# A change to a kernel

A Trainium2 kernel in raw Bass. Each change is traced through the code before it is run; then its result is given, and at the end why.

## The inputs

From the reference program:

~~~python
D_MODEL = 1024
BATCH = 1
SEQ = 1024
DEPTH = 1
GRID_W = 64
CTX_LEN = 256
CHUNK = 128
GMLP_HEADS = 4
GMLP_W = D_MODEL // 2
GMLP_DH = GMLP_W // GMLP_HEADS
MLSTM_HEADS = 4
MLSTM_W = D_MODEL // 2
MLSTM_DH = MLSTM_W // MLSTM_HEADS
D_MIX = GMLP_W + MLSTM_W
CONV_W = 3
N_EXPERTS = 16
EC_FACTOR = 2
D_EXPERT = 2 * D_MODEL
EPS = 1e-6
U_COL = 0
VG_COL = GMLP_W
Q_COL = 2 * GMLP_W
O_COL = Q_COL + MLSTM_W
K_COL = O_COL + MLSTM_W
PROJ_W = K_COL + 2 * MLSTM_W + 4 * MLSTM_HEADS
kernel_name = 'hybrid_gmlp_mlstm_expert_choice_dit_block'
_drawn_inputs = setup_inputs
def setup_inputs(seed: int = 0) -> dict:
    key = jax.random.key(seed)
    ks = jax.random.split(key, 22)
    nrm = lambda k, shape, s: jax.random.normal(k, shape, jnp.float32) * s
    f_bias = jnp.linspace(3.0, 6.0, MLSTM_HEADS, dtype=jnp.float32)
    return {
        'x': nrm(ks[0], (BATCH, SEQ, D_MODEL), 1.0),
        'c': nrm(ks[1], (BATCH, D_MODEL), 1.0),
        'ctx': nrm(ks[2], (BATCH, CTX_LEN, D_MODEL), 1.0),
        'c_ctx': nrm(ks[3], (D_MODEL,), 1.0),
        'w_mod': nrm(ks[4], (DEPTH, D_MODEL, 6 * D_MODEL), 0.5 * D_MODEL ** -0.5),
        'b_mod': nrm(ks[5], (DEPTH, 6 * D_MODEL), 0.02),
        'norm_mix_g': 1.0 + nrm(ks[6], (DEPTH, D_MODEL), 0.02),
        'w_in': nrm(ks[7], (DEPTH, D_MODEL, PROJ_W), D_MODEL ** -0.5),
        'conv_q': nrm(ks[8], (DEPTH, CONV_W, MLSTM_W), CONV_W ** -0.5),
        'conv_k': nrm(ks[9], (DEPTH, CONV_W, MLSTM_W), CONV_W ** -0.5),
        'b_igate': nrm(ks[10], (DEPTH, 2, MLSTM_HEADS), 0.1),
        'b_fgate': f_bias + nrm(ks[11], (DEPTH, 2, MLSTM_HEADS), 0.1),
        'gmlp_ws': nrm(ks[12], (DEPTH, GMLP_HEADS, CHUNK, CHUNK), CHUNK ** -0.5),
        'gmlp_bs': 1.0 + nrm(ks[13], (DEPTH, GMLP_HEADS, CHUNK), 0.02),
        'mlstm_norm_g': 1.0 + nrm(ks[14], (DEPTH, MLSTM_W), 0.02),
        'w_out': nrm(ks[15], (DEPTH, D_MIX, D_MODEL), D_MIX ** -0.5),
        'norm_ffn_g': 1.0 + nrm(ks[16], (DEPTH, D_MODEL), 0.02),
        'w_router': nrm(ks[17], (DEPTH, D_MODEL, N_EXPERTS), D_MODEL ** -0.5),
        'w_gate_e': nrm(ks[18], (DEPTH, N_EXPERTS, D_MODEL, D_EXPERT), D_MODEL ** -0.5),
        'w_up_e': nrm(ks[19], (DEPTH, N_EXPERTS, D_MODEL, D_EXPERT), D_MODEL ** -0.5),
        'w_down_e': nrm(ks[20], (DEPTH, N_EXPERTS, D_EXPERT, D_MODEL), D_EXPERT ** -0.5),
        'final_g': 1.0 + nrm(ks[21], (D_MODEL,), 0.02),
    }
def setup_inputs(seed=0):
    import zlib
    import numpy as np
    out = dict(_drawn_inputs(seed))
    spreads = {}
    factors = {'ctx': 16.374,
     'norm_mix_g': 7.75,
     'b_igate': 64.0,
     'gmlp_bs': 8.0,
     'mlstm_norm_g': 8.0,
     'norm_ffn_g': 8.0,
     'final_g': 7.372}
    for name, (base, spread) in spreads.items():
        noise = np.random.default_rng([zlib.crc32(name.encode()), seed]).standard_normal(out[name].shape)
        drawn = base * np.exp(spread * noise) if base else spread * noise
        out[name] = jnp.asarray(drawn.astype(out[name].dtype))
    for name, factor in factors.items():
        out[name] = (out[name] * factor).astype(out[name].dtype)
    return out
~~~

## The kernel

This version passes the check below. Parts that the changes do not touch are left out, as marked.

~~~python
import math
from contextlib import ExitStack
import concourse.bass as bass
from concourse import mybir
ALU = mybir.AluOpType
ACT = mybir.ActivationFunctionType
AX = mybir.AxisListType
F32 = mybir.dt.float32
F32R = mybir.dt.float32r
BF16 = mybir.dt.bfloat16
U32 = mybir.dt.uint32
P = 128
EPS = 1e-6
# ... lines 14 to 20 stand in the diff
    KT = D // P
    NT = T // P
    NTC = TC // P
    NE = w_router.shape[2]
    CAP = 2 * T // NE
    H = gmlp_ws.shape[1]
    W = H * P
    DE = w_gate_e.shape[3]
    ROWS = 32 + H
# ... lines 30 to 38 left out
    wout = w_out[0].rearrange("(k p) n -> p k n", p=P)
    Q0, O0, K0 = 2 * W, 3 * W, 4 * W
# ... lines 41 to 59 stand in the diff
            return st.enter_context(nc.sbuf_tensor(name, shape, dt))
        def sem(name):
            return es.enter_context(nc.semaphore(name))
        ring = sb(es, "ring", [P, MSLOT, KT, W])
        ident = sb(es, "ident", [P, P])
        ones = sb(es, "ones", [P, P])
# ... lines 66 to 74 stand in the diff
        idx_u = sb(es, "idx_u", [P, NE], U32)
        gatec = sb(es, "gatec", [P, NE])
        mx = ExitStack()
        ygT = sb(mx, "ygT", [P, H, T])
# ... lines 79 to 84 stand in the diff
        zrow = sb(m2, "zrow", [ROWS, TC])
        rowU = sb(m2, "rowU", [ROWS, TA])
# ... lines 87 to 99 left out
        mvg = sb(m2, "mvg", [P, NT, 2])
        rsd = sb(m2, "rsd", [P, NT, H])
        floorc = sb(m2, "floorc", [ROWS, 1])
        kT = sb(m2, "kT", [P, H, T])
# ... lines 104 to 109 left out
        hT = sb(pj, "hT", [P, KT, T])
# ... lines 111 to 114 left out
        wsT = sb(pj, "wsT", [P, H, P])
# ... lines 116 to 130 left out
        grow = sb(op, "grow", [P, D])
        a2row = sb(op, "a2row", [P, D])
        b2row = sb(op, "b2row", [P, D])
# ... lines 134 to 137 left out
        h2T = sb(op, "h2T", [P, 2, KT, P])
        sq = sb(op, "sq", [P, D])
# ... lines 140 to 161 left out
        ps = es.enter_context(nc.psum_tensor("ps", [P, 8, 512], F32))
# ... lines 163 to 167 left out
        vecs_in = sem("vecs_in")
        ws_in = sem("ws_in")
        bs_in = sem("bs_in")
# ... lines 171 to 177 stand in the diff
        xt_free = sem("xt_free")
        vec_t = sem("vec_t")
        vcol_ready = sem("vcol_ready")
# ... lines 181 to 187 stand in the diff
        lnf_ready = sem("lnf_ready")
        convk_done = sem("convk_done")
# ... lines 190 to 200 left out
        vgstat_ready = sem("vgstat_ready")
        vgroot_ready = sem("vgroot_ready")
# ... lines 203 to 224 left out
        hstat_ready = sem("hstat_ready")
        hroot_ready = sem("hroot_ready")
# ... lines 227 to 235 stand in the diff
        op_free = sem("op_free")
        x2_ready = sem("x2_ready")
# ... lines 238 to 273 left out
        def chain(eng, s):
            n = [0]
            def link(ins):
                n[0] += 1
                ins.then_inc(s, 1)
                eng.wait_ge(s, n[0])
            return link
        def two(a, b):
            return ps[:, a:b, :].rearrange("p b n -> p (b n)")
# ... lines 283 to 285 left out
        def eview(m):
            i = m // 2 % ESLOT
# ... lines 288 to 298 stand in the diff
        NVEC = at
        vecs = g2row[:, 0:P]
        wsraw = g2row[:, P:P + H * P].rearrange("p (h q) -> p h q", h=H)
        HALF = 512
        NH2 = T // HALF
        GROUPS = [("g", 0, 0)] + [("g", 1, h) for h in range(NH2)]
        for ct in range(H):
# ... lines 306 to 308 left out
        for kind in "uoq":
            GROUPS += [(kind, ct, h) for ct in range(H) for h in range(NH2)]
        GAT = {g: n for n, g in enumerate(GROUPS)}
        PIECE_OF = {"kc": ("in", K0), "k": ("in", K0), "vc": ("in", V0), "v": ("in", V0), "vg": ("in", W),
                    "u": ("in", 0), "o": ("in", O0), "q": ("in", Q0)}
        def block_of(d, j):
            if j == 0:
                return 0, TC
            c0 = j - 1 if d == 0 else NT - j
            return TC + c0 * P, TC + (c0 + 1) * P
        def run(t, d, j):
# ... lines 320 to 325 stand in the diff
        def chunk(s):
# ... lines 327 to 329 left out
        block = es.enter_context(nc.Block())
        @block.gpsimd
        def _(pool):
            link = chain(pool, pool_step)
            for t in range(4):
                src = cf[t * P:(t + 1) * P, :] if t < NTC else xf[(t - NTC) * P:(t - NTC + 1) * P, :]
                pool.dma_start(xs[:, t, :], src).then_inc(x_in[t], 16)
# ... lines 337 to 361 left out
            for n in range(4):
                src = w_in[0][:, G0 + H * n:G0 + H * (n + 1)].rearrange("(k p) n -> p k n", p=P)
                pool.dma_start(wg[:, :, 32 * n:32 * n + H], src).then_inc(gates_in, 16)
                b = (b_igate, b_fgate)[n // 2][0, n % 2].rearrange("(h a) -> h a", a=1)
                pool.dma_start(gbias[32 * n:32 * n + H, :], b).then_inc(gates_in, 16)
            pool.dma_start(bsb[:], gmlp_bs[0].partition_broadcast(P)).then_inc(bs_in, 16)
# ... lines 368 to 373 stand in the diff
            link(pool.memset(sel[:], 0.0))
# ... lines 375 to 379 left out
            link(last)
# ... lines 381 to 390 stand in the diff
                pool.wait_ge(h2_out[i], 16 * (NT // 2))
                pool.wait_ge(x2_out[i], 16 * (NT // 2))
            def gather(e):
                pool.sem_inc(pool_turn, 1)
                pool.indirect_dma_start(
                    out=xe[:, :], out_offset=None, in_=ffn_in,
                    in_offset=bass.IndirectOffsetOnAxis(ap=idx_e[:, 0:1], axis=0)).then_inc(xe_in, 16)
            def scatter(e):
                pool.wait_ge(yw_done, e + 1)
                pool.sem_inc(pool_turn, 1)
                pool.indirect_dma_start(
                    out=stream, out_offset=bass.IndirectOffsetOnAxis(ap=idx_e[:, 1:2], axis=0),
                    in_=yw[:, :], in_offset=None, compute_op=ALU.add).then_inc(added, 16)
# ... lines 404 to 416 left out
            scatter(NE - 1)
# ... lines 418 to 433 stand in the diff
                if m < 2 * GUC:
                    w, c0 = (w_gate_e, w_up_e)[m % 2], m // 2 * W
                    src = w[0][e, :, c0:c0 + W].rearrange("(k p) n -> p k n", p=P)
                    dst = eslot(m % ESLOT)
                else:
                    r0 = (m - 2 * GUC) * DK * P
                    src = w_down_e[0][e, r0:r0 + DK * P, :].rearrange("(k p) n -> p k n", p=P)
                    dst = eslot(m % ESLOT).rearrange("p k n -> p (k n)").rearrange("p (k n) -> p k n", k=DK)
                sp.dma_start(dst, src).then_inc(e_in[m % ESLOT], 16)
            for m in range(EC):
                if m < MSLOT:
                    sp.wait_ge(op_done, NT)
                elif m < ESLOT:
                    sp.wait_ge(ym_ready, 1)
                else:
                    sp.wait_ge(lo_done, 2 * (m - ESLOT + 1))
                load(0, m)
            with sp.Fori(1, NE) as e:
                for m in range(EC):
                    sp.wait_ge(lo_done, e * (2 * EC) + 2 * (m - ESLOT + 1))
                    load(e, m)
            sp.wait_ge(lo_done, 2 * EC * NE)
            sp.wait_ge(added, 16 * NE)
            for t in range(NT):
                sp.dma_start(finv[:, t, :], stream[t * P:(t + 1) * P, :]).then_inc(fin_in[t], 16)
            for t in range(NT):
                sp.wait_ge(fin_ready, t + 1)
                sp.dma_start(out[0][t * P:(t + 1) * P, :], finv[:, t, :]).then_inc(out_in, 16)
            sp.wait_ge(out_in, 16 * NT)
# ... lines 463 to 475 stand in the diff
                dst = hcT[:, :, t * P:(t + 1) * P] if t < NTC else hT[:, :, (t - NTC) * P:(t - NTC + 1) * P]
                b = 2 * (t % 2)
                act.activation(dst, two(b, b + 2).rearrange("p (k t) -> p k t", k=KT), ACT.Copy).then_inc(xt_free, 1)
            for t in range(NTC + NT):
# ... lines 480 to 482 left out
                link(act.activation(raw[:, 1:1 + D], xs[:, t % 4, :], ACT.Square, accum_out=stat[:, 0, t:t + 1]))
                act.activation(stat[:, 1, t:t + 1], stat[:, 0, t:t + 1], ACT.Sqrt, bias=epsc[:],
                               scale=1.0 / D).then_inc(ss_ready, 1)
# ... lines 486 to 495 stand in the diff
                act.wait_ge(pj_done, g + 1)
                act.activation(dst, src, f).then_inc(pj_free, 1)
            act.wait_ge(gates_in, 8 * 16)
            for kind, blk, h in GROUPS[0:1 + NH2]:
                g = GAT[kind, blk, h]
                a, n = (0, TC) if blk == 0 else (TC + h * HALF, HALF)
                act.wait_ge(pj_done, g + 1)
                act.activation(rowU[:, a:a + n], ps[0:ROWS, g % 4, 0:n], ACT.Identity, bias=gbias[0:ROWS, :])
                act.activation(rowF[:, a:a + n], ps[64:64 + ROWS, g % 4, 0:n], ACT.Identity,
                               bias=gbias[64:64 + ROWS, :]).then_inc(pj_free, 1)
            act.wait_ge(nab_ready, 1)
            link(act.activation(rowB[:], rowB[:], ACT.Exp))
            act.activation(rowB[:], rowB[:], ACT.Ln, bias=1.0).then_inc(lnf_ready, 1)
            for ct in range(H):
                if ct >= 1:
                    act.wait_ge(convk_done, ct)
# ... lines 512 to 521 left out
            act.activation(kT[:, H - 1], kT[:, H - 1], ACT.Silu).then_inc(k_ready, 1)
# ... lines 523 to 528 left out
            act.activation(rowB[:, TC:TA], rowB[:, TC:TA], ACT.Exp, scale=-1.0, bias=floorc[:]).then_inc(rowe_ready, 1)
            act.wait_ge(roww_ready, 1)
            act.activation(rowU[:], rowU[:], ACT.Exp).then_inc(rowe_ready, 1)
            for n in range(NT):
                g = GAT["vg", n, 0]
                take(g, vg[:, n, :], ps[:, g % 4, :], ACT.Gelu_apprx_tanh)
            for ct in range(H):
                for h in range(NH2):
                    g = GAT["u", ct, h]
# ... lines 538 to 543 stand in the diff
                    take(g, ymT[:, ct, h * HALF:(h + 1) * HALF], ps[:, g % 4, :], ACT.Sigmoid)
            act.wait_ge(s_free, NT)
            for ct in range(H):
                if ct >= 1:
                    act.wait_ge(convq_done, ct)
# ... lines 549 to 551 left out
                if ct >= 1:
                    act.activation(qT[:, ct - 1], qT[:, ct - 1], ACT.Silu).then_inc(q_ready, 1)
            act.wait_ge(convq_done, H)
            act.activation(qT[:, H - 1], qT[:, H - 1], ACT.Silu).then_inc(q_ready, 1)
# ... lines 556 to 559 left out
            for s in range(NS + 1):
                if s < NS:
                    d, c0 = STEPS[s][1], chunk(s)
                    if s < NSU:
# ... lines 564 to 567 left out
                        act.activation(kt[:, s % 2], ps[:, 0, :].rearrange("p (h d) -> p h d", h=H),
                                       ACT.Copy).then_inc(kt_c, 1)
# ... lines 570 to 572 left out
                    for h in range(H):
                        last = act.activation(et[:, s % 2, h], ps[:, 2, h * P:(h + 1) * P], ACT.Exp,
                                              bias=colU[:, c0, 32 * d + h:32 * d + h + 1])
                    last.then_inc(e_done, 1)
                if s >= 1:
# ... lines 578 to 580 left out
                    act.activation(den[:, (s - 1) % 2, 0, :].rearrange("p (a b) -> p a b", a=2),
                                   ps[:, 4:6, 0:2 * V1].rearrange("p a (b v) -> p a b v", v=V1)[:, :, :, P],
# ... lines 583 to 593 stand in the diff
                    act.wait_ge(rt_done, t - 1)
                act.activation(h2T[:, t % 2], two(4, 6).rearrange("p (k t) -> p k t", k=KT),
                               ACT.Copy).then_inc(h2_c, 1)
            for t in range(NT):
                act.wait_ge(x2_ready, t + 1)
# ... lines 599 to 604 stand in the diff
                if t >= 1:
                    act.wait_ge(h2_ready, t)
                    act.dma_start(ffn_in[(t - 1) * P:t * P, :], h2[:, (t - 1) % 2, :]).then_inc(h2_out[(t - 1) % 2], 16)
                    feature_copy(t - 1)
            act.wait_ge(h2_ready, NT)
            act.dma_start(ffn_in[(NT - 1) * P:NT * P, :], h2[:, (NT - 1) % 2, :]).then_inc(h2_out[(NT - 1) % 2], 16)
# ... lines 611 to 646 left out
            for t in range(NT):
# ... lines 648 to 654 left out
                act.activation(stat[:, 1, t:t + 1], stat[:, 0, t:t + 1], ACT.Sqrt, bias=epsc[:],
                               scale=1.0 / D).then_inc(froot_ready, 1)
        @block.tensor
        def _(pe):
# ... lines 659 to 671 stand in the diff
                for k in range(KT):
# ... lines 673 to 693 stand in the diff
                    pe.wait_ge(pj_free, g - 3)
                o = ps[:, g % 4, :]
# ... lines 696 to 706 stand in the diff
                for k in range(KT):
                    if kind in ("vc", "v", "vg"):
                        src = hcT if kind == "vc" else hT
                        last = mm(o, src[:, k, i * P:(i + 1) * P], w[:, k, :], k == 0, k == KT - 1)
                    elif kind == "kc":
                        last = mm(o[:, 0:TC], w[:, k, i * P:(i + 1) * P], hcT[:, k, :], k == 0, k == KT - 1)
# ... lines 713 to 719 left out
            for n in range(NT):
                last = pe.transpose(ps[:, 4, n * ROWS:(n + 1) * ROWS], rowU[:, TC + n * P:TC + (n + 1) * P],
                                    ident[0:ROWS, 0:ROWS])
# ... lines 723 to 729 stand in the diff
                    pe.wait_ge(s_free, n - 1)
                for h in range(H):
                    last = mm(ps[:, 6 + n % 2, h * P:(h + 1) * P], vg[:, n, h * P:(h + 1) * P], wsT[:, h], True, True)
# ... lines 733 to 764 left out
            def front(s):
                d, c0 = STEPS[s][1], chunk(s)
# ... lines 767 to 790 left out
            def back(s):
                d, c0 = STEPS[s][1], chunk(s)
# ... lines 793 to 817 left out
            for s in range(NS):
# ... lines 819 to 857 stand in the diff
                    last = pe.transpose(ps[:, 4 + k // 4, k % 4 * P:(k % 4 + 1) * P],
                                        h2[:, t % 2, k * P:(k + 1) * P], ident[:])
# ... lines 860 to 939 left out
        def _(dve):
# ... lines 941 to 966 stand in the diff
            dve.wait_ge(lnf_ready, 1)
# ... lines 968 to 976 left out
            dve.nop().then_inc(rowU_ready, 1)
# ... lines 978 to 1002 left out
            dve.tensor_scalar(rowM[:, TC:TA], rowM[:, TC:TA], -1.0, None, ALU.mult).then_inc(rowx_ready, 1)
# ... lines 1004 to 1011 left out
            for ct in range(H):
                dve.wait_ge(pj_free, GAT["k", ct, NH2 - 1] + 1)
                link(conv(kTc[:, ct], rawc, TC, VROW["conv_k"], ct))
                conv(kT[:, ct], raw, T, VROW["conv_k"], ct).then_inc(convk_done, 1)
            dve.wait_ge(colU_t, 1)
# ... lines 1017 to 1023 stand in the diff
            last.then_inc(vgstat_ready, 1)
            dve.wait_ge(vgroot_ready, 1)
            link(dve.reciprocal(rsd[:, :, 0], rsd[:, :, 0]))
            for n in range(NT):
# ... lines 1028 to 1033 stand in the diff
                dve.wait_ge(s_done, n + 1)
                tmp = raw[:, 1 + n % 2 * W:1 + (n % 2 + 1) * W].rearrange("p (h t) -> p h t", h=H)
                link(dve.tensor_tensor(tmp, ps[:, 6 + n % 2, :].rearrange("p (h t) -> p h t", h=H), bsb[:], ALU.add))
                yv = ygT[:, :, n * P:(n + 1) * P]
                dve.tensor_tensor(yv, yv, tmp, ALU.mult).then_inc(s_free, 1)
# ... lines 1039 to 1042 left out
            for ct in range(H):
                dve.wait_ge(pj_free, GAT["q", ct, NH2 - 1] + 1)
                conv(qT[:, ct], raw, T, VROW["conv_q"], ct).then_inc(convq_done, 1)
# ... lines 1046 to 1066 left out
            def close_step(s):
                d, c0 = STEPS[s][1], chunk(s)
# ... lines 1069 to 1100 left out
            for s in range(NS + 1):
                if s < NS:
                    d, c0 = STEPS[s][1], chunk(s)
                    if s < NSU:
                        if s >= 2:
                            dve.wait_ge(su_done, s - 1)
                        weigh(vw[:, s % 2], NTC + c0, d).then_inc(vw_done, 1)
# ... lines 1108 to 1112 left out
                    dve.tensor_tensor(qs[:, s % 2], qT[:, :, c0 * P:(c0 + 1) * P],
                                      ps[:, 3, :].rearrange("p (h t) -> p h t", h=H), ALU.mult).then_inc(qs_done, 1)
                    dve.wait_ge(e_done, s + 1)
                    dve.tensor_tensor(st[:, s % 2], et[:, s % 2],
                                      ps[:, 1, :].rearrange("p (h t) -> p h t", h=H), ALU.mult).then_inc(st_done, 1)
                if s >= 1:
                    if s >= 3:
# ... lines 1120 to 1129 stand in the diff
                for h in range(H):
                    last = dve.tensor_scalar(hs[:, n, h], hs[:, n, h], mv[:, n, h, 0:1], rsd[:, n, h:h + 1],
                                             ALU.subtract, ALU.mult)
                last.then_inc(hn_ready, 1)
            for h in range(H):
                dve.wait_ge(hn_t, h + 1)
                last = dve.scalar_tensor_tensor(out=ymT[:, h], in0=two(2 * h, 2 * h + 2),
# ... lines 1137 to 1150 stand in the diff
                if t >= 2:
                    dve.wait_ge(h2_out[t % 2], 16 * (t // 2))
                    dve.wait_ge(h2_t, t - 1)
# ... lines 1154 to 1160 stand in the diff
                    dve.wait_ge(x2_out[t % 2], 16 * (t // 2))
                dve.tensor_tensor(x2[:, t % 2], two(2 * (t % 2), 2 * (t % 2) + 2), grow[:], ALU.mult).then_inc(op_free, 1)
                dve.wait_ge(xr_in[t % 2], 16 * (t // 2 + 1))
                dve.wait_ge(op_free, t + 1)
                dve.tensor_tensor(x2[:, t % 2], x2[:, t % 2], xr[:, t % 2], ALU.add).then_inc(x2_ready, 1)
# ... lines 1166 to 1252 left out
def kernel(**inputs):
# ... lines 1254 to 1257 left out
    arrays, args = {}, []
    for name in _INS:
        a = np.ascontiguousarray(inputs[name])
        arrays[f"in_{name}"] = a
        args.append(nc.dram_tensor(f"in_{name}", a.shape, mybir.dt.from_np(a.dtype), kind="ExternalInput").ap())
    shape = inputs["x"].shape
# ... lines 1264 to 1269 stand in the diff
~~~

## The check

Each version is built for the chip and then run in the instruction-level simulator with its race detector on. The run must end, and the outputs must be finite and agree with the reference within bounds. A version can fail by a data race, a semaphore race, a deadlock, NaN or inf, wrong values, a read of memory that it has not written, or a refusal by the build. The simulator fills memory that was never written with NaN and refuses most reads of bytes that still belong to an earlier tile.

## Change 1, to the kernel above

~~~diff
--- before.py
+++ after.py
@@ -14,7 +14,7 @@
 MASKED = -1e30
 def hybrid_block(nc, x, c, ctx, c_ctx, w_mod, b_mod, norm_mix_g, w_in, conv_q, conv_k, b_igate, b_fgate,
                  gmlp_ws, gmlp_bs, mlstm_norm_g, w_out, norm_ffn_g, w_router, w_gate_e, w_up_e,
-                 w_down_e, final_g, out, ffn_in, stream):
+                 w_down_e, final_g, out, ffn_in, stream, modrows):
     D = x.shape[2]
     T = x.shape[1]
     TC = ctx.shape[1]
@@ -41,19 +41,23 @@
     V0, G0 = K0 + W, K0 + 2 * W
     MODC = 6 * D // W
     MOD_A = 2 * D // W
-    PIECES = [("mod", i) for i in range(MOD_A)]
-    PIECES += [("in", K0), ("in", V0), ("in", W), ("in", 0), ("in", Q0), ("in", O0)]
-    PIECES += [("mod", i) for i in range(MOD_A, MODC)]
-    PIECES += [("out", 0), ("out", 1)]
-    PIECE = {p: n for n, p in enumerate(PIECES)}
-    NPIECE = len(PIECES)
+    MOD_B = MODC - MOD_A
     MSLOT = 2
+    MOD_ORDER = [0, 2, 1, 3]
+    PIECES = [(("mod", i), n % 2) for n, i in enumerate(MOD_ORDER)]
+    PIECES += [(("in", K0), 0), (("in", V0), 1)]
+    PIECES += [(("mod", MOD_A + i), 0) for i in range(4)] + [(("in", W), 0)]
+    PIECES += [(("mod", MOD_A + i), 1) for i in (4, 5)] + [(("in", 0), 1)]
+    PIECES += [(("mod", MOD_A + i), 0) for i in (6, 7)] + [(("in", O0), 0), (("in", Q0), 1)]
+    PIECES += [(("out", 0), 0), (("out", 1), 1)]
+    SLOT = dict(PIECES)
+    TURN = {p: sum(s == q for _, q in PIECES[:n + 1]) for n, (p, s) in enumerate(PIECES)}
     ESLOT = 4
     GUC = DE // W
     DK = KT * W // D
     DC = DE // P // DK
     EC = 2 * GUC + DC
-    assert EC % ESLOT == 0 and NPIECE % MSLOT == 0
+    assert EC % ESLOT == 0 and MOD_A == 4 and MOD_B == 8
     es = ExitStack()
     with es:
         def sb(st, name, shape, dt=F32):
@@ -66,9 +70,8 @@
         epsc = sb(es, "epsc", [P, 1])
         vcol = sb(es, "vcol", [P, P])
         scol = sb(es, "scol", [P, KT, 2])
-        mod = sb(es, "mod", [P, 6 * KT, 2])
+        mod = sb(es, "mod", [P, 2 * KT, 2])
         amix = sb(es, "amix", [P, KT, 2])
-        affn = sb(es, "affn", [P, KT])
         stat = sb(es, "stat", [P, 4, 16])
         g2row = sb(es, "g2row", [P, D])
         idx_f = sb(es, "idx_f", [P, NE])
@@ -79,6 +82,7 @@
         hcT = ygT[:, :, :].rearrange("p h t -> p (h t)")[:, 0:KT * TC].rearrange("p (k t) -> p k t", k=KT)
         ymT = sb(mx, "ymT", [P, H, T])
         xs = ymT[:, :, :].rearrange("p h t -> p (h t)").rearrange("p (s d) -> p s d", s=4)
+        macc = ymT[:, :, :].rearrange("p h t -> p (h t)").rearrange("p (i n) -> p i n", i=MOD_B)
         m2 = ExitStack()
         identb = sb(m2, "identb", [P, P], BF16)
         maskb = sb(m2, "maskb", [P, 2, H, P], BF16)
@@ -171,7 +175,19 @@
         gates_in = sem("gates_in")
         x_in = [sem(f"x_in{i}") for i in range(4)]
         piece_in = [sem(f"piece_in{i}") for i in range(MSLOT)]
-        piece_used = sem("piece_used")
+        moda_done = sem("moda_done")
+        moda_c = sem("moda_c")
+        moda_t = sem("moda_t")
+        moda_ready = sem("moda_ready")
+        macc_in = sem("macc_in")
+        macc_ready = sem("macc_ready")
+        modb_done = sem("modb_done")
+        modb_ready = sem("modb_ready")
+        modrows_out = sem("modrows_out")
+        g_in = sem("g_in")
+        s2_in = sem("s2_in")
+        g2_in = sem("g2_in")
+        a2_ready = sem("a2_ready")
         ss_ready = sem("ss_ready")
         xn_ready = sem("xn_ready")
         xt_ready = sem("xt_ready")
@@ -181,7 +197,8 @@
         scol_ready = sem("scol_ready")
         ws_t = sem("ws_t")
         wsT_ready = sem("wsT_ready")
-        h_ready = sem("h_ready")
+        h_even = sem("h_even")
+        h_odd = sem("h_odd")
         pj_done = sem("pj_done")
         pj_free = sem("pj_free")
         nab_ready = sem("nab_ready")
@@ -227,9 +244,6 @@
         hn_ready = sem("hn_ready")
         hn_t = sem("hn_t")
         ym_ready = sem("ym_ready")
-        dg_ready = sem("dg_ready")
-        row_t = sem("row_t")
-        row_c = sem("row_c")
         wr_in = sem("wr_in")
         xr_in = [sem(f"xr_in{i}") for i in range(2)]
         op_done = sem("op_done")
@@ -288,11 +302,12 @@
             v = (ring[:, i] if i < MSLOT else ring2[:, i - MSLOT]).rearrange("p k n -> p (k n)")
             n = KT * W // 2
             return v[:, m % 2 * n:(m % 2 + 1) * n]
-        def landed_piece(eng, n):
-            eng.wait_ge(piece_in[n % MSLOT], 16 * (n // MSLOT + 1))
+        def landed_piece(eng, piece):
+            eng.wait_ge(piece_in[SLOT[piece]], 16 * TURN[piece])
+        mrow = kT[:, :, 0:W]
         VROW = {}
         at = 0
-        for name, n in (("b_mod", 6 * KT), ("c", KT), ("c_ctx", KT), ("mix_g", KT), ("ffn_g", KT),
+        for name, n in (("b_mod", 6 * KT), ("c", KT), ("c_ctx", KT), ("mix_g", KT),
                         ("conv_q", 3 * H), ("conv_k", 3 * H), ("mlstm_g", H)):
             VROW[name] = at
             at += n
@@ -320,6 +335,7 @@
             a, b = block_of(d, j)
             v = t[32 * d:32 * d + H, a:b]
             return v if d == 0 else v[:, ::-1]
+        START = "t0 t1 t2 t3 r0 t4 t5 c0 r1 t6 t7 c1 r2 t8 t9 c2 r3 c3".split()
         STEPS = [(j, d) for j in range(NT) for d in range(2)]
         NS = len(STEPS)
         NSU = NS - 2
@@ -368,6 +384,12 @@
             for t in range(4, NTC + NT):
                 pool.wait_ge(xt_ready, t - 3)
                 pool.dma_start(xs[:, t % 4, :], xf[(t - NTC) * P:(t - NTC + 1) * P, :]).then_inc(x_in[t % 4], 16)
+            pool.wait_ge(xt_ready, NTC + NT)
+            link(pool.memset(macc[:], 0.0))
+            pool.dma_start(macc[0:1].rearrange("p i n -> p (i n)"),
+                           b_mod[0:1, MOD_A * W:MODC * W]).then_inc(macc_in, 16)
+            pool.wait_ge(modb_ready, MOD_B)
+            pool.dma_start(modrows, macc[0:1].rearrange("p i n -> p (i n)")).then_inc(modrows_out, 16)
             pool.wait_ge(pj_done, len(GROUPS))
             pool.wait_ge(q_ready, H)
             pool.wait_ge(s_free, NT)
@@ -381,10 +403,15 @@
             pool.sem_inc(sel_ready, 1)
             pool.wait_ge(ym_ready, 1)
             pool.dma_start(wr[:], w_router[0].rearrange("(k p) n -> p k n", p=P)).then_inc(wr_in, 16)
+            for dst, src, s in ((grow, modrows[:, 0:D], g_in), (b2row, modrows[:, D:2 * D], s2_in),
+                                (a2row, modrows[:, 2 * D:3 * D], s2_in), (sq, norm_ffn_g, s2_in),
+                                (g2row, modrows[:, 3 * D:4 * D], g2_in)):
+                pool.dma_start(dst[:], src[0].partition_broadcast(P)).then_inc(s, 16)
             for t in range(NT):
                 if t >= 2:
                     pool.wait_ge(x2_ready, t - 1)
                 pool.dma_start(xr[:, t % 2, :], xf[t * P:(t + 1) * P, :]).then_inc(xr_in[t % 2], 16)
+            pool.wait_ge(g2_in, 16)
             pool.wait_ge(idx_ready, 1)
             pool.dma_start(fgrow[:], final_g.partition_broadcast(P)).then_inc(fg_in, 16)
             for i in range(2):
@@ -418,16 +445,20 @@
             pool.wait_ge(added, 16 * NE)
         @block.sync
         def _(sp):
-            for n, (kind, c0) in enumerate(PIECES):
-                if n >= MSLOT:
-                    k0, i0 = PIECES[n - MSLOT]
-                    if k0 == "mod":
-                        sp.wait_ge(piece_used, i0 + 1)
+            before = {}
+            for (kind, c0), slot in PIECES:
+                if slot in before:
+                    k0, i0 = before[slot]
+                    if k0 == "mod" and i0 < MOD_A:
+                        sp.wait_ge(moda_done, MOD_ORDER.index(i0) + 1)
+                    elif k0 == "mod":
+                        sp.wait_ge(macc_ready, i0 - MOD_A + 1)
                     else:
                         sp.wait_ge(pj_done, 1 + max(g for g, v in enumerate(GROUPS) if PIECE_OF.get(v[0]) == (k0, i0)))
                 src = {"mod": lambda: wmod[:, :, c0 * W:(c0 + 1) * W], "in": lambda: win[:, :, c0:c0 + W],
                        "out": lambda: wout[:, :, c0 * W:(c0 + 1) * W]}[kind]()
-                sp.dma_start(ring[:, n % MSLOT], src).then_inc(piece_in[n % MSLOT], 16)
+                sp.dma_start(ring[:, slot], src).then_inc(piece_in[slot], 16)
+                before[slot] = kind, c0
             def eslot(m):
                 return ring[:, m] if m < MSLOT else ring2[:, m - MSLOT]
             def load(e, m):
@@ -463,13 +494,17 @@
         @block.scalar
         def _(act):
             link = chain(act, act_step)
-            rows = {"b_mod": b_mod[0], "c": c[0], "c_ctx": c_ctx, "mix_g": norm_mix_g[0], "ffn_g": norm_ffn_g[0],
+            rows = {"b_mod": b_mod[0], "c": c[0], "c_ctx": c_ctx, "mix_g": norm_mix_g[0],
                     "conv_q": conv_q[0].rearrange("j n -> (j n)"), "conv_k": conv_k[0].rearrange("j n -> (j n)"),
                     "mlstm_g": mlstm_norm_g[0]}
             for name, v in rows.items():
                 n = v.shape[0] // P
                 act.dma_start(vecs[VROW[name]:VROW[name] + n, :], v.rearrange("(r p) -> r p", p=P)).then_inc(vecs_in, 16)
             act.dma_start(wsraw[:], gmlp_ws[0].rearrange("h p q -> p h q")).then_inc(ws_in, 16)
+            act.wait_ge(vcol_ready, 1)
+            act.activation(scol[:].rearrange("p k c -> p c k"),
+                           vcol[:, VROW["c"]:VROW["c"] + 2 * KT].rearrange("p (c k) -> p c k", c=2),
+                           ACT.Silu).then_inc(scol_ready, 1)
             act.wait_ge(consts_in, 1)
             def norm_copy(t):
                 act.wait_ge(xt_ready, t + 1)
@@ -486,10 +521,12 @@
                 if t >= 1:
                     norm_copy(t - 1)
             norm_copy(NTC + NT - 1)
-            act.wait_ge(vcol_ready, 1)
-            act.activation(scol[:].rearrange("p k c -> p c k"),
-                           vcol[:, VROW["c"]:VROW["c"] + 2 * KT].rearrange("p (c k) -> p c k", c=2),
-                           ACT.Silu).then_inc(scol_ready, 1)
+            for half in range(2):
+                act.wait_ge(moda_ready, 2 * half + 2)
+                for src, cond in ((hcT, 1), (hT, 0)):
+                    for k in range(half * KT // 2 + 1, (half + 1) * KT // 2, 2):
+                        act.activation(src[:, k], src[:, k], ACT.Identity, scale=amix[:, k, cond:cond + 1],
+                                       bias=mod[:, k, cond:cond + 1]).then_inc(h_odd, 1)
             act.wait_ge(ws_t, 1)
             act.activation(wsT[:], ps[:, 5, :].rearrange("p (h q) -> p h q", h=H), ACT.Copy).then_inc(wsT_ready, 1)
             def take(g, dst, src, f=ACT.Copy):
@@ -538,6 +575,7 @@
                     take(g, ygT[:, ct, h * HALF:(h + 1) * HALF], ps[:, g % 4, :], ACT.Gelu_apprx_tanh)
             act.wait_ge(vgstat_ready, 1)
             act.activation(rsd[:, :, 0], mvg[:, :, 1], ACT.Sqrt, bias=epsc[:]).then_inc(vgroot_ready, 1)
+            act.wait_ge(modrows_out, 16)
             for ct in range(H):
                 for h in range(NH2):
                     g = GAT["o", ct, h]
@@ -583,11 +621,6 @@
                                    ACT.Abs).then_inc(abs_done, 1)
             act.wait_ge(hstat_ready, 1)
             act.activation(rsd[:], mv[:, :, :, 1], ACT.Sqrt, bias=epsc[:]).then_inc(hroot_ready, 1)
-            act.wait_ge(ym_ready, 1)
-            for r, dst in enumerate((grow, a2row, b2row, g2row)):
-                act.wait_ge(row_t, r + 1)
-                b = 4 + 2 * (r % 2)
-                act.activation(dst[:], two(b, b + 2), ACT.Copy).then_inc(row_c, 1)
             def feature_copy(t):
                 act.wait_ge(h2_t, t + 1)
                 if t >= 2:
@@ -599,6 +632,8 @@
                 act.dma_start(stream[t * P:(t + 1) * P, :], x2[:, t % 2, :]).then_inc(x2_out[t % 2], 16)
                 if t >= 1:
                     act.wait_ge(ss2_ready, t)
+                else:
+                    act.wait_ge(a2_ready, 1)
                 link(act.activation(sq[:], x2[:, t % 2, :], ACT.Square, accum_out=stat[:, 0, t:t + 1]))
                 act.activation(stat[:, 1, t:t + 1], stat[:, 0, t:t + 1], ACT.Sqrt, bias=epsc[:],
                                scale=1.0 / D).then_inc(ss2_ready, 1)
@@ -659,13 +694,9 @@
             def mm(o, l, r, start, stop):
                 return pe.matmul(o, l, r, start=start, stop=stop)
             pe.wait_ge(consts_in, 1)
-            pe.wait_ge(vecs_in, 16 * 8)
+            pe.wait_ge(vecs_in, 16 * 7)
             pe.transpose(ps[:, 4, 0:NVEC], vecs[0:NVEC, :], ident[0:NVEC, 0:NVEC]).then_inc(vec_t, 1)
-            pe.wait_ge(ws_in, 16)
-            for h in range(H):
-                last = pe.transpose(ps[:, 5, h * P:(h + 1) * P], wsraw[:, h], ident[:])
-            last.then_inc(ws_t, 1)
-            for t in range(NTC + NT):
+            def token_tile(t):
                 pe.wait_ge(xn_ready, t + 1)
                 if t >= 2:
                     pe.wait_ge(xt_free, t - 1)
@@ -673,21 +704,36 @@
                     last = pe.transpose(ps[:, 2 * (t % 2) + k // 4, k % 4 * P:(k % 4 + 1) * P],
                                         xs[:, t % 4, k * P:(k + 1) * P], ident[:])
                 last.then_inc(xt_ready, 1)
-            def modulation(i):
-                n = PIECE["mod", i]
-                landed_piece(pe, n)
+            def mod_rows(n):
+                piece = "mod", MOD_ORDER[n]
+                landed_piece(pe, piece)
+                if n == 1:
+                    pe.wait_ge(vcol_ready, 1)
+                if n >= 2:
+                    pe.wait_ge(moda_c, n - 1)
+                for k in range(KT):
+                    last = mm(ps[0:2, (6, 4)[n % 2], :], scol[:, k, :], ring[:, SLOT[piece], k, :],
+                              k == 0, k == KT - 1)
+                last.then_inc(moda_done, 1)
+            def mod_cols(n):
+                pe.wait_ge(moda_c, n + 1)
+                if n >= 2:
+                    pe.wait_ge(moda_ready, n - 1)
                 for ct in range(W // P):
-                    j = i * (W // P) + ct
-                    for k in range(KT):
-                        last = mm(ps[:, 7, 2 * j:2 * j + 2], ring[:, n % MSLOT, k, ct * P:(ct + 1) * P],
-                                  scol[:, k, :], k == 0, k == KT - 1)
-                last.then_inc(piece_used, 1)
-            pe.wait_ge(scol_ready, 1)
-            for i in range(MOD_A):
-                modulation(i)
-            pe.wait_ge(h_ready, 1)
+                    last = pe.transpose(ps[:, (7, 5)[n % 2], 2 * ct:2 * ct + 2], mrow[0:2, n, ct * P:(ct + 1) * P],
+                                        ident[0:2, 0:2])
+                last.then_inc(moda_t, 1)
+            for what in START:
+                {"t": token_tile, "r": mod_rows, "c": mod_cols}[what[0]](int(what[1:]))
+            pe.wait_ge(ws_in, 16)
+            for h in range(H):
+                last = pe.transpose(ps[:, 6, h * P:(h + 1) * P], wsraw[:, h], ident[:])
+            last.then_inc(ws_t, 1)
             pe.wait_ge(gates_in, 8 * 16)
             pe.wait_ge(xt_free, NTC + NT)
+            def features_ready(k, c):
+                half, n = k // (KT // 2), k % (KT // 2) // 2
+                pe.wait_ge((h_even, h_odd)[k % 2], half * KT // 2 + (KT // 4) * c + n + 1)
             def group(g):
                 kind, i, h = GROUPS[g]
                 if g >= 4:
@@ -696,11 +742,12 @@
                 if kind == "g":
                     src, a, n = (hcT, 0, TC) if i == 0 else (hT, h * HALF, HALF)
                     for k in range(KT):
+                        features_ready(k, min(i, 1))
                         last = mm(o[:, 0:n], wg[:, k, :], src[:, k, a:a + n], k == 0, k == KT - 1)
                     last.then_inc(pj_done, 1)
                     return
-                piece = PIECE[PIECE_OF[kind]]
-                w = ring[:, piece % MSLOT]
+                piece = PIECE_OF[kind]
+                w = ring[:, SLOT[piece]]
                 first = GROUPS[g - 1][0] == "g" or PIECE_OF[GROUPS[g - 1][0]] != PIECE_OF[kind]
                 if first:
                     landed_piece(pe, piece)
@@ -723,7 +770,14 @@
             last.then_inc(colU_t, 1)
             for g in range(GAT["vg", 0, 0], GAT["q", 0, 0]):
                 group(g)
+                i = g - GAT["u", 0, 0]
+                if 0 <= i < MOD_B:
+                    pe.wait_ge(macc_ready, i + 1)
+                    if i >= 3:
+                        pe.wait_ge(modb_ready, i - 2)
+                    mm(ps[0:1, 5 + i % 3, :], ones[:, 0:1], macc[:, i, :], True, True).then_inc(modb_done, 1)
             pe.wait_ge(vln_ready, 1)
+            pe.wait_ge(modb_ready, MOD_B)
             pe.wait_ge(wsT_ready, 1)
             for n in range(NT):
                 if n >= 2:
@@ -819,39 +873,27 @@
                 if s + 1 < NS:
                     front(s + 1)
                 back(s)
-                if s < MODC - MOD_A:
-                    modulation(MOD_A + s)
             for h in range(H):
                 pe.wait_ge(hn_ready, NT)
                 for n in range(NT):
                     last = pe.transpose(ps[:, 2 * h + n // 4, n % 4 * P:(n % 4 + 1) * P], hs[:, n, h], ident[:])
                 last.then_inc(hn_t, 1)
-            for r in range(4):
-                pe.wait_ge(dg_ready, r + 1)
-                if r >= 2:
-                    pe.wait_ge(row_c, r - 1)
-                for k in range(KT):
-                    last = mm(ps[:, 4 + 2 * (r % 2) + k // 4, k % 4 * P:(k % 4 + 1) * P], ones[:],
-                              h2T[:, r % 2, k], True, True)
-                last.then_inc(row_t, 1)
             def y_tile(k, t):
                 src = ygT if k < H else ymT
                 return src[:, k % H, t * P:(t + 1) * P]
             pe.wait_ge(ym_ready, 1)
-            pw = PIECE["out", 0]
-            landed_piece(pe, pw)
-            landed_piece(pe, pw + 1)
+            landed_piece(pe, ("out", 0))
+            landed_piece(pe, ("out", 1))
             def out_projection(t):
                 if t >= 2:
                     pe.wait_ge(op_free, t - 1)
                 for n in range(2):
                     for k in range(KT):
-                        last = mm(ps[:, 2 * (t % 2) + n, :], y_tile(k, t), ring[:, (pw + n) % MSLOT, k, :],
+                        last = mm(ps[:, 2 * (t % 2) + n, :], y_tile(k, t), ring[:, SLOT["out", n], k, :],
                                   k == 0, k == KT - 1)
                 last.then_inc(op_done, 1)
             def to_features(t):
                 pe.wait_ge(h2_ready, t + 1)
-                pe.wait_ge(row_c, 4)
                 if t >= 1:
                     pe.wait_ge(h2_c, t)
                 for k in range(KT):
@@ -941,26 +983,50 @@
             link = chain(dve, dve_step)
             dve.wait_ge(vec_t, 1)
             dve.tensor_copy(vcol[:, 0:NVEC], ps[:, 4, 0:NVEC]).then_inc(vcol_ready, 1)
-            for t in range(NTC + NT):
+            def token_norm(t):
                 dve.wait_ge(ss_ready, t + 1)
                 link(dve.reciprocal(stat[:, 2, t:t + 1], stat[:, 1, t:t + 1]))
                 dve.tensor_scalar(xs[:, t % 4, :], xs[:, t % 4, :], stat[:, 2, t:t + 1], None,
                                   ALU.mult).then_inc(xn_ready, 1)
-            def bias_cols(a, b):
-                bias = vcol[:, VROW["b_mod"] + a:VROW["b_mod"] + b].unsqueeze(2).to_broadcast([P, b - a, 2])
-                link(dve.tensor_tensor(mod[:, a:b, :], ps[:, 7, 2 * a:2 * b].rearrange("p (j c) -> p j c", c=2),
+            def mod_copy(n):
+                dve.wait_ge(moda_done, n + 1)
+                dve.tensor_copy(mrow[0:2, n, :], ps[0:2, (6, 4)[n % 2], :]).then_inc(moda_c, 1)
+            def mod_bias(n):
+                nc4 = W // P
+                a = MOD_ORDER[n] * nc4
+                bias = vcol[:, VROW["b_mod"] + a:VROW["b_mod"] + a + nc4].unsqueeze(2).to_broadcast([P, nc4, 2])
+                dve.wait_ge(moda_t, n + 1)
+                link(dve.tensor_tensor(mod[:, a:a + nc4, :],
+                                       ps[:, (7, 5)[n % 2], 0:2 * nc4].rearrange("p (j c) -> p j c", c=2),
                                        bias, ALU.add))
-            dve.wait_ge(vcol_ready, 1)
-            dve.wait_ge(piece_used, MOD_A)
-            bias_cols(0, 2 * KT)
-            mixg = vcol[:, VROW["mix_g"]:VROW["mix_g"] + KT].unsqueeze(2).to_broadcast([P, KT, 2])
-            link(dve.scalar_tensor_tensor(out=amix[:], in0=mod[:, KT:2 * KT, :], scalar=1.0, in1=mixg,
-                                          op0=ALU.add, op1=ALU.mult))
+                if a >= KT:
+                    k = a - KT
+                    mixg = vcol[:, VROW["mix_g"] + k:VROW["mix_g"] + k + nc4].unsqueeze(2).to_broadcast([P, nc4, 2])
+                    link(dve.scalar_tensor_tensor(out=amix[:, k:k + nc4], in0=mod[:, a:a + nc4, :], scalar=1.0,
+                                                  in1=mixg, op0=ALU.add, op1=ALU.mult))
+                dve.nop().then_inc(moda_ready, 1)
+            for what in START:
+                if what[0] == "t":
+                    token_norm(int(what[1:]))
+                elif what[0] == "r":
+                    mod_copy(int(what[1:]))
+                else:
+                    mod_bias(int(what[1:]))
             dve.wait_ge(xt_free, NTC + NT)
-            for k in range(KT):
-                dve.tensor_scalar(hcT[:, k], hcT[:, k], amix[:, k, 1:2], mod[:, k, 1:2], ALU.mult, ALU.add)
-                last = dve.tensor_scalar(hT[:, k], hT[:, k], amix[:, k, 0:1], mod[:, k, 0:1], ALU.mult, ALU.add)
-            last.then_inc(h_ready, 1)
+            for half in range(2):
+                dve.wait_ge(moda_ready, 2 * half + 2)
+                for src, cond in ((hcT, 1), (hT, 0)):
+                    for k in range(half * KT // 2, (half + 1) * KT // 2, 2):
+                        dve.tensor_scalar(src[:, k], src[:, k], amix[:, k, cond:cond + 1], mod[:, k, cond:cond + 1],
+                                          ALU.mult, ALU.add).then_inc(h_even, 1)
+            def mod_partial(i):
+                piece = "mod", MOD_A + i
+                landed_piece(dve, piece)
+                for k in range(KT):
+                    link(dve.scalar_tensor_tensor(out=macc[:, i, :], in0=ring[:, SLOT[piece], k, :],
+                                                  scalar=scol[:, k, 0:1], in1=macc[:, i, :],
+                                                  op0=ALU.mult, op1=ALU.add))
+                dve.nop().then_inc(macc_ready, 1)
             dve.wait_ge(pj_free, 1 + NH2)
             dve.scalar_tensor_tensor(out=rowB[:], in0=rowF[:], scalar=-1.0, in1=rowF[:], op0=ALU.mult,
                                      op1=ALU.min).then_inc(nab_ready, 1)
@@ -1017,7 +1083,13 @@
             dve.tensor_copy(colU[:], ps[:, 4, 0:NT * ROWS].rearrange("p (n r) -> p n r", n=NT)).then_inc(colU_ready, 1)
             dve.tensor_tensor(rowU[:, 0:TC], rowU[:, 0:TC], mend_t[:, 0:1].to_broadcast([ROWS, TC]), ALU.subtract)
             dve.tensor_tensor(lat(rowU), lat(rowU), per_block(mend_t), ALU.subtract).then_inc(roww_ready, 1)
+            dve.wait_ge(macc_in, 16)
+            for i in range(4):
+                mod_partial(i)
             for n in range(NT):
+                if n == NT - 2:
+                    for i in (4, 5):
+                        mod_partial(i)
                 dve.wait_ge(pj_free, GAT["vg", n, 0] + 1)
                 link(dve.bn_stats(bns[:, n, 0, :], vg[:, n, :]))
                 last = dve.bn_aggr(mvg[:, n, :], bns[:, n, 0, :])
@@ -1028,6 +1100,11 @@
                 last = dve.tensor_scalar(vg[:, n, :], vg[:, n, :], mvg[:, n, 0:1], rsd[:, n, 0:1],
                                          ALU.subtract, ALU.mult)
             last.then_inc(vln_ready, 1)
+            for i in (6, 7):
+                mod_partial(i)
+            for i in range(MOD_B):
+                dve.wait_ge(modb_done, i + 1)
+                last = dve.tensor_copy(macc[0:1, i, :], ps[0:1, 5 + i % 3, :]).then_inc(modb_ready, 1)
             dve.wait_ge(bs_in, 16)
             dve.wait_ge(pj_free, GAT["u", H - 1, NH2 - 1] + 1)
             for n in range(NT):
@@ -1120,10 +1197,6 @@
                         dve.wait_ge(state_up, min(s - 2, NSU))
                     close_step(s - 1)
             dve.nop().then_inc(hstat_ready, 1)
-            dve.wait_ge(piece_used, MODC)
-            bias_cols(2 * KT, 6 * KT)
-            link(dve.scalar_tensor_tensor(out=affn[:], in0=mod[:, 4 * KT:5 * KT, 0], scalar=1.0,
-                                          in1=vcol[:, VROW["ffn_g"]:VROW["ffn_g"] + KT], op0=ALU.add, op1=ALU.mult))
             dve.wait_ge(hroot_ready, 1)
             link(dve.reciprocal(rsd[:], rsd[:]))
             for n in range(NT):
@@ -1137,14 +1210,6 @@
                                                 scalar=vcol[:, VROW["mlstm_g"] + h:VROW["mlstm_g"] + h + 1],
                                                 in1=ymT[:, h], op0=ALU.mult, op1=ALU.mult)
             last.then_inc(ym_ready, 1)
-            dve.wait_ge(ym_ready, 1)
-            for r, col in enumerate((lambda k: mod[:, 2 * KT + k, 0:1], lambda k: affn[:, k:k + 1],
-                                     lambda k: mod[:, 3 * KT + k, 0:1], lambda k: mod[:, 5 * KT + k, 0:1])):
-                if r >= 2:
-                    dve.wait_ge(row_t, r - 1)
-                for k in range(KT):
-                    last = dve.tensor_scalar(h2T[:, r % 2, k], ident[:], col(k), None, ALU.mult)
-                last.then_inc(dg_ready, 1)
             def normed(t):
                 dve.wait_ge(ss2_ready, t + 1)
                 link(dve.reciprocal(stat[:, 2, t:t + 1], stat[:, 1, t:t + 1]))
@@ -1154,7 +1219,11 @@
                 link(dve.scalar_tensor_tensor(out=h2[:, t % 2], in0=x2[:, t % 2], scalar=stat[:, 2, t:t + 1],
                                               in1=a2row[:], op0=ALU.mult, op1=ALU.mult))
                 dve.tensor_tensor(h2[:, t % 2], h2[:, t % 2], b2row[:], ALU.add).then_inc(h2_ready, 1)
-            dve.wait_ge(row_c, 4)
+            dve.wait_ge(s2_in, 3 * 16)
+            dve.scalar_tensor_tensor(out=a2row[:], in0=a2row[:], scalar=1.0, in1=sq[:], op0=ALU.add,
+                                     op1=ALU.mult).then_inc(a2_ready, 1)
+            dve.wait_ge(a2_ready, 1)
+            dve.wait_ge(g_in, 16)
             for t in range(NT):
                 dve.wait_ge(op_done, t + 1)
                 if t >= 2:
@@ -1264,6 +1333,7 @@
     out = nc.dram_tensor("out_0", shape, F32, kind="ExternalOutput").ap()
     ffn_in = nc.dram_tensor("ffn_in", shape[1:], F32, kind="Internal").ap()
     stream = nc.dram_tensor("stream", shape[1:], F32, kind="Internal").ap()
-    hybrid_block(nc, *args, out, ffn_in, stream)
+    modrows = nc.dram_tensor("modrows", (1, 4 * shape[2]), F32, kind="Internal").ap()
+    hybrid_block(nc, *args, out, ffn_in, stream, modrows)
     r = run_bass_kernel_spmd(nc, [arrays], core_ids=[0])
     return r.results[0]["out_0"]
~~~

### Trace

1. Hunks in order.
- Signature, end of file: new DRAM tensor `modrows` (1, 4096).
- `PIECES`: slots and turns are explicit (`SLOT`, `TURN`); `MOD_ORDER` is [0, 2, 1, 3].
- SBUF: `mod` shrinks, `affn` goes, `macc` is a view of `ymT`, `mrow` a view of `kT`.
- Semaphores: `piece_used`, `h_ready`, `dg_ready`, `row_t`, `row_c` go; the `moda_*`, `modb_*`, `macc_*`, `h_even`/`h_odd`, `g_in`, `s2_in`, `g2_in`, `a2_ready` and `modrows_out` families come.
- `VROW` loses `ffn_g`.
- Pool: clears `macc`, loads the bias row, stores `modrows`, broadcasts five rows.
- SP: new piece waits.
- ACT: `scol` moves earlier; odd feature blocks; `wsT` copy left as it was; wait on `modrows_out`; row copies go.
- PE: `START` order, banks 6/4 and 7/5, gate transposes into bank 6, `modb` matmuls in banks 5 to 7.
- DVE: mirrored start, even blocks, `mod_partial`, `modb` copies, `a2row` product.

2. Vector rows: 48+8+8+8+12+12+4 = 100 = `NVEC`. Seven row DMAs match `vecs_in, 16 * 7`. `c` and `c_ctx` remain adjacent, so the 16-column `scol` read is right.

3. Does `mod_rows(0)` read `scol` before it is written? The wait on `scol_ready` is gone. PE reaches r0 after t0 to t3, each waiting on `xn_ready`. DVE raises that after `ss_ready`, which ACT raises on an instruction behind the `scol` activation. The Trainium skill, in its PSUM page, calls the ScalarE queue strict FIFO, and the increment sits on a later ACT engine instruction. The same chain covers r1 to r3. This closes on `dve.wait_ge(ss_ready, t + 1)`.

4. Start banks. Token tiles use 0 to 3. r0 writes bank 6, r1 bank 4 (after `vcol_ready`, so the copy out of bank 4 is finished), r2 bank 6 after `moda_c` 1, r3 bank 4 after `moda_c` 2. c0 writes bank 7, c1 bank 5, c2 bank 7 after `moda_ready` 1, c3 bank 5 after `moda_ready` 2. Each `mod_cols` writes columns `2 * ct:2 * ct + 2` for ct 0 to 3, that is columns 0 to 7 only. DVE follows the same `START` list, so its blocking waits line up with PE: r0 on PE precedes t4, and DVE copies r0 before normalising t4. No cycle here.

5. Slots at the start: mod 0 in slot 0, mod 2 in slot 1, mod 1 in slot 0 after `moda_done` 1, mod 3 in slot 1 after `moda_done` 2. `TURN` gives 1, 1, 2, 2. These agree with `landed_piece`.

6. Feature counts. Even k: half 0 gives hcT k=0, 2 as counts 1, 2 and hT k=0, 2 as 3, 4. `features_ready(2, 1)` gives 0 + 2 + 1 + 1 = 4. For k=6, c=1: 4 + 2 + 1 + 1 = 8. Odd k runs the same way on ACT. Closed.

7. The gate weights. PE now executes `last = pe.transpose(ps[:, 6, h * P:(h + 1) * P], wsraw[:, h], ident[:])` and raises `ws_t`. ACT executes `act.wait_ge(ws_t, 1)` and then `act.activation(wsT[:], ps[:, 5, :].rearrange(...), ACT.Copy)`. Does any line move the reader to bank 6? The activation is a context line of its hunk, so it still reads bank 5.

8. What does bank 5 hold at that read? The old writer of all 512 columns was this same transpose loop, now aimed at bank 6. Earlier writes are token tiles (banks 0 to 3), the vector transpose (4), rows (6/4) and columns (7/5). Only c1 and c3 reach bank 5, in columns 0 to 7. The next writer, `mm(ps[0:1, 5 + i % 3, :], ...)`, comes with the u groups and covers one partition. It is behind `pj_free` counts that ACT raises only after this copy. Columns 8 to 511 are therefore unwritten on every schedule. ACT reads 504 columns of NaN fill on 128 partitions into `wsT`, which every spatial gating matmul would consume. The read is ordered behind c3 by `act.wait_ge(moda_ready, 2 * half + 2)` with value 4, so it is no race.

9. Second-phase pieces. DVE runs partials 0 to 3 before the vg statistics, and 4 and 5 at n == 6. SP loads W after `macc_ready` 4 and piece ("in", 0) after `macc_ready` 6. Both are reachable, since vg tiles 0 to 5 need only W.

10. Does the PE loop over u groups progress? After group u0, u1 and u2 it waits for `macc_ready` 1, 2, 3, already met. After u3, i = 3, so `pe.wait_ge(modb_ready, i - 2)` asks for 1. DVE raises `modb_ready` only after `mod_partial` 6 and 7, which stand behind `dve.wait_ge(vgroot_ready, 1)`. ACT raises `vgroot_ready` after its loop of eight u takes, the last needing `pj_done` of u7. PE has not issued u4. PE waits on DVE, DVE on ACT, ACT on PE: a cycle on every schedule.

11. Could the cycle stop things before step 8's read? No. ACT's `wsT` copy comes before its first gate take, long before u3, and nothing in the start phase depends on `modb_ready`. The run would read bank 5 first.

12. Remaining places. The pool's `macc` clear follows `xt_ready` 10, so `xs` is no longer needed. `mrow` lies in `kT`, which the later conv writes after the projection groups. The tail reads `modrows` behind `ym_ready`, which follows ACT's o takes and their `modrows_out` wait. `sq` as operand of `a2row` precedes ACT's Square by `a2_ready`. The new `scalar_tensor_tensor` operands all lie in SBUF. These close.

13. Weighing. Two faults hold on every schedule: the `wsT` copy reads bank 5 while its data sits in bank 6, and the PE/DVE/ACT cycle closes at u3. The first is met earlier in the run. It is a read of PSUM never written, which could also be reported as NaN on the way. If the simulator let the NaN flow, a hang would be reported instead. The forecast is failure by the unwritten read.

Verdict before the run: it reads memory that it has not written, or goes out of bounds (chance of passing: 2 in 100).

### Result

The version failed with a data race.

~~~text
RaceCondition: Single-core race (core 0)
READ(hT) without proper synchronization with prior op WRITE(hT) which is Activation instruction #38, but this READ is only synchronized with Activation instructions through #37.
Prior Instruction I-481 : ACT Activation wait:S[xt_ready]>=9 out=[dt.float32@hT_set+768:[[8192, 128], [1024, 8], [1, 128]]] in=[dt.float32@ps_set:[[4096, 128], [1, 1024]], 0, 1, 0] func=ActivationFunctionType.Copy  update:S[xt_free]++1
Current Instruction I-487 : ACT Activation out=[dt.float32@hT_set+1024:[[8192, 128], [1, 1024]]] in=[dt.float32@hT_set+1024:[[8192, 128], [1, 1024]], dt.float32@mod_set+2:[[32, 128], [1, 1]], dt.float32@amix_set+2:[[16, 128], [1, 1]], 0] func=ActivationFunctionType.Identity  update:S[h_odd]++1
~~~

## Trying a fix

The message says that I-487, ACT's odd-block scaling of `hT`, reads from offset 1024 (k = 1) behind Activation instructions only through #37, while I-481, `norm_copy(8)`'s write into `hT`, is #38. The change moved half the scaling to ACT behind `act.wait_ge(moda_ready, 2 * half + 2)`; nothing there counts `xt_free`. DVE keeps its `xt_free` wait. Queue order is no completion, so ACT needs the same wait for `NTC + NT`.

Two more faults are mended. Steps 7 and 8 show `wsT` copied from bank 5 while its transposes fill bank 6. Step 10 shows the cycle at u3 through `vgroot_ready`. `vgstat_ready` needs only vg takes and partials 0 to 5, so ACT's root can precede the u takes, keeping the interleaved `modb` matmuls.

~~~diff
--- before.py
+++ after.py
@@ -522,4 +522,5 @@
                     norm_copy(t - 1)
             norm_copy(NTC + NT - 1)
+            act.wait_ge(xt_free, NTC + NT)
             for half in range(2):
                 act.wait_ge(moda_ready, 2 * half + 2)
@@ -529,5 +530,5 @@
                                        bias=mod[:, k, cond:cond + 1]).then_inc(h_odd, 1)
             act.wait_ge(ws_t, 1)
-            act.activation(wsT[:], ps[:, 5, :].rearrange("p (h q) -> p h q", h=H), ACT.Copy).then_inc(wsT_ready, 1)
+            act.activation(wsT[:], ps[:, 6, :].rearrange("p (h q) -> p h q", h=H), ACT.Copy).then_inc(wsT_ready, 1)
             def take(g, dst, src, f=ACT.Copy):
                 act.wait_ge(pj_done, g + 1)
@@ -570,10 +571,10 @@
                 g = GAT["vg", n, 0]
                 take(g, vg[:, n, :], ps[:, g % 4, :], ACT.Gelu_apprx_tanh)
+            act.wait_ge(vgstat_ready, 1)
+            act.activation(rsd[:, :, 0], mvg[:, :, 1], ACT.Sqrt, bias=epsc[:]).then_inc(vgroot_ready, 1)
             for ct in range(H):
                 for h in range(NH2):
                     g = GAT["u", ct, h]
                     take(g, ygT[:, ct, h * HALF:(h + 1) * HALF], ps[:, g % 4, :], ACT.Gelu_apprx_tanh)
-            act.wait_ge(vgstat_ready, 1)
-            act.activation(rsd[:, :, 0], mvg[:, :, 1], ACT.Sqrt, bias=epsc[:]).then_inc(vgroot_ready, 1)
             act.wait_ge(modrows_out, 16)
             for ct in range(H):
~~~

The `xt_free` count of 10 covers every token copy before ACT scales. Bank 6 is free for the gate transposes, since c3 waited for `moda_c` 4, and its copy precedes the `pj_free` counts the u groups need. With the root before the u takes, DVE reaches partials 6 and 7 and the `modb` copies without u4. The risk is a hidden fault in a left-out line: a reader of `g2row` or of reused banks, or an aliased buffer. A pass is likelier than not. Chance of passing: 77 in 100.

The patched version passed the check.

The passing run confirms the patched version in the simulator; it was not run on a chip. The patch cures the race, but no run tested the bank 6 and `vgroot_ready` hunks alone. "needs only vg takes and partials 0 to 5" omits `dve.wait_ge(macc_in, 16)`. "`modb` copies without u4" holds for copies 0 to 3. The u takes no longer overlap the vg statistics; all `modb` matmuls after u7 would keep that.

## Why change 1 failed

The rule comes from the message: program order on ACT is not synchronization, so a completion must be waited for. `moda_ready` >= 2 stands for c1, which PE and DVE run before t8, so it says nothing of the last copies. Before the change DVE did all the scaling, protected by `dve.wait_ge(xt_free, NTC + NT)`.

On a chip the outcome is unclear. The Trainium skill's VectorE page measures stale same-engine reads, including a ScalarE accumulator output used as the next op's `scale`. Here two `hcT` activations stand between `norm_copy(9)` and I-487, and the page says of DVE that one intervening op removes the effect. Not run on a chip.

The trace in hindsight. No step examined the in-place read of `hT` on ACT. Step 6 counted `h_odd` for PE and ended with "Odd k runs the same way on ACT. Closed", assuming the inputs were ready. Comparing the waits in front of the even loop on DVE and the odd loop on ACT would have shown the difference.

Step 11's "The run would read bank 5 first" holds only against the u3 cycle. As a forecast of the run it is false: the odd activations stand before the `wsT` copy. Step 13 orders its two faults rightly but misses this third one, so its forecast falls.

The bank 5 read of steps 7 and 8 and the u3 cycle of step 10 hold in the printed code, but the failing run reached neither. The patched version has neither: `wsT` is read from bank 6, and ACT raises `vgroot_ready` before its first u take.

To carry over. When work moves to the engine that produced its input, check that this engine also gets the completion wait the former consumer had on that input. A semaphore that follows an earlier part of the schedule, as `moda_ready` does here, does not cover the last writes.
